# A change to a kernel

A Trainium2 kernel in raw Bass. Each change is traced through the code before it is run; then its result is given, and at the end why.

## The inputs

From the reference program:

~~~python
D_MODEL = 1024
BATCH = 1
SEQ = 256
DEPTH = 2
GRID_W = 64
CTX_LEN = 256
N_MIXERS = 2
N_CONV_LAYERS = (DEPTH + 1) // 2
N_ATTN_LAYERS = DEPTH // 2
CONV_CH = D_MODEL
CONV_WIDTH = 31
CONV_PAD = CONV_WIDTH // 2
HEAD_DIM = 64
N_HEADS = D_MODEL // HEAD_DIM
N_KV_HEADS = N_HEADS // 4
GROUP = N_HEADS // N_KV_HEADS
Q_DIM = N_HEADS * HEAD_DIM
KV_DIM = N_KV_HEADS * HEAD_DIM
WINDOW = 128
BLOCK = 128
ROPE_THETA = 10000.0
ROPE_PAIRS = HEAD_DIM // 4
N_EXPERTS = 16
N_GROUPS = 4
EXPERTS_PER_GROUP = N_EXPERTS // N_GROUPS
TOP_K = 2
D_EXPERT = D_MODEL // 2
EPS = 1e-6
NEG_INF = -1e30
kernel_name = "hybrid_conv_swa_moe_diffusion_block"
_drawn_inputs = setup_inputs
def setup_inputs(seed: int = 0) -> dict:
    key = jax.random.key(seed)
    ks = jax.random.split(key, 25)
    def nrm(k, shape, scale):
        return jax.random.normal(k, shape, jnp.float32) * scale
    d, f = D_MODEL, D_EXPERT
    return {
        "x": nrm(ks[0], (BATCH, SEQ, d), 1.0),
        "c": nrm(ks[1], (BATCH, d), 1.0),
        "ctx": nrm(ks[2], (BATCH, CTX_LEN, d), 1.0),
        "c_ctx": nrm(ks[3], (d,), 1.0),
        "w_mod": nrm(ks[4], (DEPTH, d, 6 * d), 0.5 * d ** -0.5),
        "b_mod": nrm(ks[5], (DEPTH, 6 * d), 0.02),
        "norm1_g": 1.0 + nrm(ks[6], (DEPTH, d), 0.02),
        "norm2_g": 1.0 + nrm(ks[7], (DEPTH, d), 0.02),
        "conv_w_pw1": nrm(ks[8], (N_CONV_LAYERS, d, 2 * CONV_CH), d ** -0.5),
        "conv_b_pw1": nrm(ks[9], (N_CONV_LAYERS, 2 * CONV_CH), 0.02),
        "conv_w_dw": nrm(ks[10], (N_CONV_LAYERS, CONV_WIDTH, CONV_CH), CONV_WIDTH ** -0.5),
        "conv_b_dw": nrm(ks[11], (N_CONV_LAYERS, CONV_CH), 0.02),
        "conv_ln_g": 1.0 + nrm(ks[12], (N_CONV_LAYERS, CONV_CH), 0.02),
        "conv_ln_b": nrm(ks[13], (N_CONV_LAYERS, CONV_CH), 0.02),
        "conv_w_pw2": nrm(ks[14], (N_CONV_LAYERS, CONV_CH, d), CONV_CH ** -0.5),
        "conv_b_pw2": nrm(ks[15], (N_CONV_LAYERS, d), 0.02),
        "attn_w_qkv": nrm(ks[16], (N_ATTN_LAYERS, d, Q_DIM + 2 * KV_DIM), d ** -0.5),
        "attn_w_o": nrm(ks[17], (N_ATTN_LAYERS, Q_DIM, d), Q_DIM ** -0.5),
        "attn_sink": nrm(ks[18], (N_ATTN_LAYERS, N_HEADS), 1.0),
        "router_w": nrm(ks[19], (d, N_EXPERTS), d ** -0.5),
        "router_b": nrm(ks[20], (N_EXPERTS,), 0.01),
        "moe_w_gate": nrm(ks[21], (DEPTH, N_EXPERTS, d, f), d ** -0.5),
        "moe_w_up": nrm(ks[22], (DEPTH, N_EXPERTS, d, f), d ** -0.5),
        "moe_w_down": nrm(ks[23], (DEPTH, N_EXPERTS, f, d), f ** -0.5),
        "final_g": 1.0 + nrm(ks[24], (d,), 0.02),
    }
def setup_inputs(seed=0):
    import zlib
    import numpy as np
    out = dict(_drawn_inputs(seed))
    spreads = {}
    factors = {'norm1_g': 5.793,
     'conv_b_pw1': 4.241,
     'conv_b_dw': 3.925,
     'conv_ln_g': 5.039,
     'conv_ln_b': 6.082,
     'conv_b_pw2': 2.725,
     'attn_sink': 8.0,
     'final_g': 2.852}
    for name, (base, spread) in spreads.items():
        noise = np.random.default_rng([zlib.crc32(name.encode()), seed]).standard_normal(out[name].shape)
        drawn = base * np.exp(spread * noise) if base else spread * noise
        out[name] = jnp.asarray(drawn.astype(out[name].dtype))
    for name, factor in factors.items():
        out[name] = (out[name] * factor).astype(out[name].dtype)
    return out
~~~

## The kernel

This version passes the check below. Parts that the changes do not touch are left out, as marked.

~~~python
import numpy as np
import concourse.bass as bass
from concourse import mybir
from contextlib import ExitStack
FP32 = mybir.dt.float32
I32 = mybir.dt.int32
ALU = mybir.AluOpType
ACT = mybir.ActivationFunctionType
AX = mybir.AxisListType
P = 128
D = 1024
KD = D // P
SEQ, CTX = 256, 256
NT = (SEQ + CTX) // P
NX = SEQ // P
HALF = 512
TAPS, PAD = 31, 15
HD, NH, NKV, GROUP = 64, 16, 4, 4
WINDOW = 128
GRID_W, ROPE_PAIRS, THETA = 64, 16, 10000.0
NE, NG, EPG = 16, 4, 4
F = 512
EPS = 1e-6
BIG = 1e30
TILE = 64
NTOK = (NT * P, NX * P)
MAXJ = tuple(n // TILE for n in NTOK)
ROWS = (NE + (2 * NTOK[0] - NE) // TILE) * TILE + TILE
ROOM = ROWS + MAXJ[0] * TILE
MOD_THIRD = 2048
DMA_CREDIT = 16
CREDIT = 1
SLOTS, SLOTW = 3, 3 * D * F // P
RING = ((0, 1, 2), (1, 0, 2))
KV_BANKS = ((2, 4), (3, 6), (0, 0), (1, 2))
Q_BANKS = ((0, 0, 1), (0, 1, 3), (1, 0, 5), (1, 1, 7))
FIRST_ORDER = (1, 2, 3, 0)
def shape_constants():
    i = np.arange(P)
    ident = np.eye(P)
    before = (i[:, None] < i[None, :]) * 1.0
# ... lines 42 to 58 left out
    def __init__(self, eng, sem, base=0):
        self.eng, self.sem, self.base, self.n = eng, sem, base, 0
    def step(self, ins):
        self.n += 1
        ins.then_inc(self.sem, 1)
        self.eng.wait_ge(self.sem, self.base + self.n)
def backbone(nc, x, c, ctx_in, c_ctx, w_mod, b_mod, norm1_g, norm2_g, w_pw1, b_pw1, w_dw, b_dw, ln_g, ln_b,
             w_pw2, b_pw2, w_qkv, w_o, sink, router_w, router_b, w_gate, w_up, w_down, final_g,
             small_c, mask_c, out):
    mod_d = nc.dram_tensor("mod_d", [6, 2, MOD_THIRD], FP32, kind="Internal").ap()
    xs_d = nc.dram_tensor("xs_d", [ROOM, D], FP32, kind="Internal").ap()
    x_src = [x[0, t * P:(t + 1) * P, :] for t in range(NX)] + [ctx_in[0, t * P:(t + 1) * P, :] for t in range(NX)]
    es = ExitStack()
    with es:
        def sb(name, shape, dt=FP32):
            return es.enter_context(nc.sbuf_tensor(name, shape, dt))
        def sem(name):
            return es.enter_context(nc.semaphore(name))
        W = sb("W", [P, SLOTS * SLOTW])
        R = W[:, 0:24576]
        V = W[:, 24576:32768]
        P1 = W[:, 32768:36864]
        E = sb("E", [P, 2048])
        P2 = sb("P2", [P, 4096])
        xr = sb("xr", [P, NT, D])
        small = sb("small", [P, 3 * P + NX * 2 * HD + NE + NG])
        ident, before, ones = small[:, 0:P], small[:, P:2 * P], small[:, 2 * P:3 * P]
        rope = small[:, 3 * P:3 * P + NX * 2 * HD].rearrange("p (t s d) -> p t s d", t=NX, s=2)
        down_e = small[:, 3 * P + NX * 2 * HD:3 * P + NX * 2 * HD + NE]
        down_g = small[:, 3 * P + NX * 2 * HD + NE:3 * P + NX * 2 * HD + NE + NG]
        cT = sb("cT", [P, 2, KD])
        cs = sb("cs", [P, KD, 32])
        vpad = sb("vpad", [P, 2, 2, SEQ + 2 * PAD])
        sg = sb("sg", [P, HALF])
        odd_sum = sb("odd_sum", [P, HALF])
        par = sb("par", [P, 2 * KD + KD + KD + KD + 2 * KD])
        b1_c = par[:, 0:2 * KD].rearrange("p (h m) -> p h m", h=2)
        bdw_c, lng_c, lnb_c = (par[:, (2 + i) * KD:(3 + i) * KD] for i in range(3))
        n1_c = par[:, 5 * KD:7 * KD].rearrange("p (l m) -> p l m", l=2)
        wdw = sb("wdw", [P, TAPS, KD])
        rw = sb("rw", [P, KD, NE])
        rb = sb("rb", [P, NE])
        sink_b = sb("sink_b", [P, NH])
        eps_t = sb("eps_t", [P, 1])
        spare = sb("spare", [P, 16])
        mod1 = sb("mod1", [P, 2, 2, 2, KD])
        A1 = sb("A1", [P, 2, 2, KD])
        zrow = sb("zrow", [P, HALF])
        ssq = sb("ssq", [P, NT])
        rstd = sb("rstd", [P, NT])
# ... lines 109 to 122 left out
        more = sb("more", [P, NE + 4], I32)
        first = sb("first", [P, NE + 4], I32)
        stat = sb("stat", [P, NX, 4, NH])
        mx = sb("mx", [P, 2])
        bank = [es.enter_context(nc.psum_tensor(f"bank{i}", [P, HALF], FP32)) for i in range(8)]
        pw1 = R[:, 0:16384].rearrange("p (j h c m) -> p j h c m", j=KD, h=2, m=KD)
        pw2 = R[:, 16384:24576].rearrange("p (m n) -> p m n", m=KD)
        mod0_w = [R[:, 16384 + MOD_THIRD * k:16384 + MOD_THIRD * (k + 1)] for k in range(4)] + \
                 [V[:, MOD_THIRD * k:MOD_THIRD * (k + 1)] for k in range(4)]
        modk_w = [V[:, MOD_THIRD * q:MOD_THIRD * (q + 1)] for q in range(4)] + [E[:, :]]
        hT0 = P1[:, :].rearrange("p (j t) -> p j t", j=KD)
        xn0 = P2[:, :].rearrange("p (t d) -> p t d", t=NT)
        u = P2[:, :].rearrange("p (m t) -> p m t", m=KD)
        modb = P1[:, 0:5 * HALF].rearrange("p (q n) -> p q n", q=5)
# ... lines 137 to 148 left out
        X = [P2[:, HALF * i:HALF * (i + 1)] for i in range(3)] + [E[:, 3 * HALF:4 * HALF]]
        XT = [P2[:, HALF * (3 + i):HALF * (4 + i)].rearrange("p (j h s) -> p j h s", j=4, h=2) for i in range(3)]
        H = [P2[:, 3072 + 256 * i:3072 + 256 * (i + 1)] for i in range(2)]
        HT = [P2[:, 3584 + 256 * i:3584 + 256 * (i + 1)].rearrange("p (j h s) -> p j h s", j=2, h=2) for i in range(2)]
        Y = [E[:, HALF * i:HALF * (i + 1)] for i in range(3)]
# ... lines 154 to 162 left out
        qT = E[:, :].rearrange("p (j t) -> p j t", j=KD)
        Sm = [R[:, 8192 + HALF * i:8192 + HALF * (i + 1)] for i in range(2)]
        Pm = [R[:, 9216 + HALF * i:9216 + HALF * (i + 1)] for i in range(2)]
        PT = [R[:, 10240 + HALF * i:10240 + HALF * (i + 1)] for i in range(2)]
        mask = R[:, 11264:12288].rearrange("p (b n) -> p b n", b=NX)
        o_t = P2[:, 0:2048].rearrange("p (t n) -> p t n", t=NX)
        oT = P2[:, 2048:4096].rearrange("p (j t) -> p j t", j=KD)
        fin_b = Vb[:, 7, :]
        G1n, B2n, A2n, G2n, n2n = (Vb[:, i, :] for i in range(5))
        c_in, cs_zero, cs_ready = sem("c_in"), sem("cs_zero"), sem("cs_ready")
        x_in = [sem(f"x_in{t}") for t in range(NT)]
        small_in, par_in = sem("small_in"), sem("par_in")
        modb_zero, modb_in = sem("modb_zero"), sem("modb_in")
        mod0_in = [sem(f"mod0_in{i}") for i in range(4)]
        pw1_in, pw2_in = sem("pw1_in"), sem("pw2_in")
        modk_in = [sem(f"modk_in{i}") for i in range(3)]
        mod_used = sem("mod_used")
        mod_done = sem("mod_done")
        mod_row = sem("mod_row")
        mod_out, mods_out = sem("mod_out"), sem("mods_out")
        mod1_in, A1_ready = sem("mod1_in"), sem("A1_ready")
        vec_in, A2_ready = sem("vec_in"), sem("A2_ready")
        ssq_done, sqrt_done, xn_ready = sem("ssq_done"), sem("sqrt_done"), sem("xn_ready")
        xT_ps, hT_act, hT_dve = sem("xT_ps"), sem("hT_act"), sem("hT_dve")
        vpad_zero = sem("vpad_zero")
        g_ps, a_ps, sg_ready, v_ready, conv_done = sem("g_ps"), sem("a_ps"), sem("sg_ready"), sem("v_ready"), sem("conv_done")
        pw1_used, sum_ps, mean_ready = sem("pw1_used"), sem("sum_ps"), sem("mean_ready")
        dif_ready, sq_ready, sq_used, var_ps = sem("dif_ready"), sem("sq_ready"), sem("sq_used"), sem("var_ps")
        std_ready, z_ready, y_ready = sem("std_ready"), sem("z_ready"), sem("y_ready")
# ... lines 192 to 197 left out
        L = range(2)
        S2 = range(2)
        def sems(name):
            return [sem(f"{name}{s}") for s in S2]
# ... lines 202 to 210 left out
        USES = [[len(range(RING[0].index(s), NE, SLOTS)) * l for s in range(SLOTS)] for l in range(2)]
        PAIRS = NE // 2
# ... lines 213 to 226 left out
        def row(v, n):
            return v.partition_broadcast(n)
# ... lines 229 to 232 left out
        def _(sp):
            for i in range(4):
                for k in (2 * i, 2 * i + 1):
                    sp.dma_start(mod0_w[k], w_mod[0].rearrange("(p k) n -> p k n", k=KD)[:, k, 0:MOD_THIRD]).then_inc(mod0_in[i], 16)
            sp.dma_start(R[:, 0:16384], w_pw1[0].rearrange("(p j) n -> p (j n)", j=KD)).then_inc(pw1_in, 16)
            sp.wait_ge(mod_done, 1)
            with sp.Fori(0, KD) as k:
                w_k = [w_mod[l].rearrange("(p k) n -> k p n", k=KD) for l in L]
                sp.wait_ge(mod_used, k * 3 + CREDIT)
                sp.dma_start(V[:, 0:4096], w_k[0][bass.ds(k, 1), :, MOD_THIRD:3 * MOD_THIRD].rearrange("k p n -> (k p) n")).then_inc(modk_in[0], 16)
                sp.wait_ge(mod_used, k * 3 + CREDIT)
                sp.dma_start(V[:, 4096:8192], w_k[1][bass.ds(k, 1), :, 0:2 * MOD_THIRD].rearrange("k p n -> (k p) n")).then_inc(modk_in[1], 16)
                sp.dma_start(E[:, :], w_k[1][bass.ds(k, 1), :, 2 * MOD_THIRD:3 * MOD_THIRD].rearrange("k p n -> (k p) n")).then_inc(modk_in[2], 16)
            sp.dma_start(R[:, 16384:24576], w_pw2[0].rearrange("(p m) n -> p (m n)", m=KD)).then_inc(pw2_in, 16)
            extra = sp.alloc_register("further_sp")
            sp.reg_mov(extra, 0)
            def count(e, l):
                sp.reg_add(extra, extra, sp.value_load(more[0:1, bass.ds(e, 1)], min_val=0, max_val=MAXJ[l] - 1))
            def moe_weights(l):
                def load(w, e, dst, signal):
                    sp.dma_start(dst.rearrange("p (h n) -> p h n", h=2), w[bass.ds(e, 1)].rearrange("e p h n -> (e p) h n")).then_inc(signal, 16)
                def gate(e, slot):
                    load(wg_v[l], e, ring[slot][:, 0:4096], gu_in[slot])
                def up(e, slot):
                    load(wu_v[l], e, ring[slot][:, 4096:8192], gu_in[slot])
                def down(e, slot):
                    load(wd_v[l], e, ring[slot][:, 8192:12288], d_in[slot])
# ... lines 260 to 310 left out
                sp.wait_ge(out_ready, t + 1)
                sp.dma_start(out[0, t * P:(t + 1) * P, :], xr[:, t, :]).then_inc(out_done, 16)
            sp.wait_ge(out_done, 16 * NX)
        @block.gpsimd
        def _(pool):
            further = pool.alloc_register("further_pool")
            pool.reg_mov(further, 0)
            nc.gpsimd.memset(cs[:, :, :], 0.0).then_inc(cs_zero, 1)
            nc.gpsimd.memset(eps_t[:, :], EPS).then_inc(cs_zero, 1)
            nc.gpsimd.memset(modb[:, 0, :], 0.0).then_inc(modb_zero, 1)
            nc.gpsimd.memset(vpad[:, :, :, :], 0.0).then_inc(vpad_zero, 1)
            nc.gpsimd.memset(more[:, :], 0).then_inc(vpad_zero, 1)
            nc.gpsimd.memset(first[:, :], 0).then_inc(vpad_zero, 1)
            for i in range(2):
                nc.gpsimd.memset(cum[i][:, :], 0.0).then_inc(vpad_zero, 1)
            nc.gpsimd.memset(zrow[:, :], 0.0).then_inc(xs_zero_src, 1)
            pool.dma_start(small[:, :], small_c).then_inc(small_in, 16)
            credits = [signal for signal in (v_ready, *h_ready, *ht_ready, *y_ready_m, ov["gu"], ov["y_ps"], ov["y"], mod_used)]
            for i, signal in enumerate(credits):
                nc.gpsimd.memset(spare[0:1, i:i + 1], 0.0).then_inc(signal, CREDIT)
            def bias_rows(slot0, third):
                for g in range(4):
                    src = b_mod[third // 3:third // 3 + 1, (third % 3) * MOD_THIRD + g * HALF:(third % 3) * MOD_THIRD + (g + 1) * HALF]
                    pool.dma_start(modb[32 * g:32 * g + 2, slot0, :], src.broadcast_to([2, HALF])).then_inc(modb_in, 16)
            pool.wait_ge(modb_zero, 1)
            bias_rows(0, 0)
            for i, signal in enumerate((*y_out, ov["out"])):
                pool.dma_start(spare[0:1, 12 + i:13 + i], small_c[0:1, 0:1]).then_inc(signal, DMA_CREDIT)
            loads = [(b1_c, b_pw1[0].rearrange("(h p m) -> p h m", h=2, m=KD)), (bdw_c, b_dw[0].rearrange("(p m) -> p m", m=KD)),
                     (lng_c, ln_g[0].rearrange("(p m) -> p m", m=KD)), (lnb_c, ln_b[0].rearrange("(p m) -> p m", m=KD)),
                     (n1_c, norm1_g.rearrange("l (p m) -> p l m", m=KD)),
                     (wdw[:, :, :], w_dw[0].rearrange("k (p m) -> p k m", m=KD)),
                     (rw[:, :, :], router_w.rearrange("(p m) e -> p m e", m=KD)),
                     (rb[:, :], row(router_b, P)), (sink_b[:, :], row(sink[0], P))]
            for dst, src in loads:
                pool.dma_start(dst, src).then_inc(par_in, 16)
            until = pool.alloc_register("until")
            def wait_count(signal, count):
                pool.reg_mov(until, count)
                pool.wait_ge(routed, 1)
                pool.wait_ge(signal, until)
            def shift_scale(l):
                pool.dma_start(mod1[:, l].rearrange("p r v j -> p (r v) j"),
                               mod_d[3 * l].rearrange("r (v p j) -> p (r v) j", v=2, j=KD)).then_inc(mod1_in, 16)
            pool.wait_ge(mod_out, 64)
            shift_scale(0)
            pool.wait_ge(xs_zero_src, 1)
            pool.wait_ge(v_ready, 2 + CREDIT)
            pool.dma_start(xs_d[0:ROWS, :].rearrange("(p a) (b n) -> p (a b) n", p=P, n=HALF),
                           zrow[:, :].unsqueeze(1).to_broadcast([P, ROWS // P * 2, HALF])).then_inc(xs_zero, 16)
            pool.wait_ge(pw1_used, 1)
            nc.gpsimd.memset(modb[:, :, :], 0.0).then_inc(modb_zero, 1)
            pool.wait_ge(modb_zero, 2)
            for third in range(1, 6):
                bias_rows(third - 1, third)
            pool.wait_ge(mod_row, 2)
            for g in range(4):
                pool.dma_start(mod_d[1:6, :, g * HALF:(g + 1) * HALF].rearrange("q r n -> r q n"), modb[32 * g:32 * g + 2, :, :]).then_inc(mods_out, 16)
            pool.wait_ge(mods_out, 64)
            shift_scale(1)
            vecs = [(G1b, 1, 0), (B2b, 1, D), (A2b, 2, 0)]
            for dst, third, off in vecs:
                for r in range(2):
                    pool.dma_start(dst[r], row(mod_d[third, r, off:off + D], P)).then_inc(vec_in, 16)
            pool.dma_start(n2b, row(norm2_g[0], P)).then_inc(vec_in, 16)
            pool.dma_start(b2b, row(b_pw2[0], P)).then_inc(vec_in, 16)
            def moe_rows(l):
# ... lines 378 to 385 left out
                pool.wait_ge(scattered, 32 * (nt if l == 0 else NT + NX))
                def load_rows(dst, at, signal):
                    for h in range(2):
                        pool.dma_start(dst[h * TILE:(h + 1) * TILE, :], xs_d[bass.ds(at, TILE), h * HALF:(h + 1) * HALF]).then_inc(signal, 16)
                def store_rows(src, at, signal):
                    for h in range(2):
                        pool.dma_start(xs_d[bass.ds(at, TILE), h * HALF:(h + 1) * HALF], src[h * TILE:(h + 1) * TILE, :]).then_inc(signal, 16)
                def start_of(e):
                    return pool.value_load(first[0:1, bass.ds(e, 1)], min_val=0, max_val=ROWS - TILE)
                def further_of(e):
                    return pool.value_load(more[0:1, bass.ds(e, 1)], min_val=0, max_val=MAXJ[l] - 1)
                def further_rows(e, s):
                    with pool.If(further_of(e) > 0):
                        load_rows(X[2 + s], pool.snap(start_of(e) + TILE), further_x[s])
# ... lines 400 to 425 left out
                if l == 0:
                    for r in range(2):
                        pool.dma_start(G2b[r], row(mod_d[2, r, D:2 * D], P)).then_inc(vec_in, 16)
                    for dst, src in [(G1n, mod_d[4, 0, 0:D]), (B2n, mod_d[4, 0, D:2 * D]), (A2n, mod_d[5, 0, 0:D]),
                                     (n2n, norm2_g[1])]:
                        pool.dma_start(dst, row(src, P)).then_inc(vec1_in, 16)
                else:
                    pool.dma_start(G2n, row(mod_d[5, 0, D:2 * D], P)).then_inc(fin_in, 16)
                    pool.dma_start(fin_b, row(final_g, P)).then_inc(fin_in, 16)
                for s in S2:
# ... lines 436 to 444 left out
            moe_rows(0)
            moe_rows(1)
        @block.scalar
        def _(act):
            further = act.alloc_register("further_act")
            act.reg_mov(further, 0)
            order = Order(act, act_order)
            for r, v in ((0, c[0]), (1, c_ctx)):
                act.dma_start(cT[:, r, :], v.rearrange("(p j) -> p j", j=KD)).then_inc(c_in, 16)
            for t in range(NT):
                act.dma_start(xr[:, t, :], x_src[t]).then_inc(x_in[t], 16)
            act.wait_ge(c_in, 32)
            act.wait_ge(cs_zero, 2)
            nc.scalar.activation(cs[:, :, 0:2].rearrange("p j r -> p r j"), cT[:, :, :], ACT.Silu).then_inc(cs_ready, 1)
            for t in range(NT):
                act.wait_ge(x_in[t], 16)
                nc.scalar.activation(xn0[:, t, :], xr[:, t, :], ACT.Square, accum_out=ssq[:, t:t + 1]).then_inc(ssq_done, 1)
            act.wait_ge(ssq_done, NT)
            nc.scalar.activation(rstd[:, :], ssq[:, :], ACT.Sqrt, bias=eps_t[:, 0:1], scale=1.0 / D).then_inc(sqrt_done, 1)
            act.wait_ge(mod_row, 1)
            for g in range(4):
                act.dma_start(mod_d[0, :, g * HALF:(g + 1) * HALF], modb[32 * g:32 * g + 2, 0, :]).then_inc(mod_out, 16)
            def modulated(l, hT, t, n):
                act.wait_ge(xT_ps, n)
                for j in range(KD // 2):
                    last = nc.scalar.activation(hT[:, j, t * P:(t + 1) * P], bank[2 * t][:, j * P:(j + 1) * P],
                                                ACT.Identity, bias=mod1[:, l, t // NX, 0, j:j + 1], scale=A1[:, l, t // NX, j:j + 1])
                last.then_inc(hT_act, 1)
            act.wait_ge(A1_ready, 1)
            for n, t in enumerate(FIRST_ORDER):
                modulated(0, hT0, t, n + 1)
            act.wait_ge(par_in, 16 * 9)
            with act.Fori(0, KD) as m:
                act.wait_ge(g_ps, m + 1)
                act.wait_ge(v_ready, m + CREDIT)
                nc.scalar.activation(sg[:, :], bank[6][:, :], ACT.Sigmoid, bias=b1_c[:, 1, bass.ds(m, 1)]).then_inc(sg_ready, 1)
            act.wait_ge(sum_ps, 1)
            nc.scalar.activation(mean, bank[7][:, :], ACT.Copy, scale=1.0 / D).then_inc(mean_ready, 1)
            sq = [sq0, sg[:, :]]
            for m in range(KD):
                act.wait_ge(dif_ready, m + 1)
# ... lines 486 to 493 left out
            def second_norm(l, ts, base):
# ... lines 495 to 499 left out
                for n, t in enumerate(ts):
                    act.wait_ge(h2T_ps, base + n + 1)
                    for half in range(2):
                        last = nc.scalar.activation(h2T[l][:, 4 * half:4 * half + 4, t * P:(t + 1) * P],
                                                    bank[2 * t + half][:, :].rearrange("p (j t) -> p j t", j=4), ACT.Copy)
                    last.then_inc(h2T_ready, 1)
                nt = len(ts)
# ... lines 507 to 529 left out
            def combine_act(t, n):
                b = t % 2
                act.wait_ge(got[b], 32 * n)
                nc.scalar.activation(comb[:, 2 * b, :], comb[:, 2 * b, :], ACT.Copy, scale=wt[:, 0, t:t + 1]).then_inc(scaled, 1)
            second_norm(0, range(NT), 0)
            moe_act(0)
            for t in range(NT):
# ... lines 537 to 540 left out
                nc.scalar.activation(rstd[:, t:t + 1], ssq[:, t:t + 1], ACT.Sqrt, bias=eps_t[:, 0:1], scale=1.0 / D).then_inc(sqrt_done, 1)
                act.wait_ge(A1_ready, 2)
                modulated(1, hT1, t, NT + t + 1)
            for n, (t, b) in enumerate(KV_BANKS):
# ... lines 545 to 552 left out
            def probs(n):
                b, h = n // NH, n % NH
                act.wait_ge(s_ready, n + 1)
                if n >= 2:
                    act.wait_ge(pT_ps, n - 1)
                nc.scalar.activation(Pm[n % 2], Sm[n % 2], ACT.Exp, bias=stat[:, b, 1, h:h + 1],
                                     accum_out=stat[:, b, 0, h:h + 1]).then_inc(p_ready, 1)
            def probs_T(n):
                act.wait_ge(pT_ps, n + 1)
                if n >= 2:
                    act.wait_ge(o_ps, n - 1)
                nc.scalar.activation(PT[n % 2], bank[4 + 2 * (n % 2)][:, :], ACT.Copy).then_inc(pT_ready, 1)
# ... lines 565 to 577 left out
            for t in range(NX):
# ... lines 579 to 582 left out
                nc.scalar.activation(rstd[:, t:t + 1], ssq[:, t:t + 1], ACT.Sqrt, bias=eps_t[:, 0:1], scale=1.0 / D).then_inc(sqrt_done, 1)
        @block.tensor
        def _(pe):
            further = pe.alloc_register("further_pe")
            pe.reg_mov(further, 0)
            further_par = [pe.alloc_register(f"further_pe{s}") for s in S2]
            for s in S2:
                pe.reg_mov(further_par[s], 0)
            def transposes(dst, srcs, signal):
                for i, src in enumerate(srcs):
                    last = nc.tensor.transpose(dst[:, i * P:(i + 1) * P], src, ident)
                last.then_inc(signal, 1)
            def rows_T(t, rows, signal):
                v = rows.rearrange("p (c j) -> p j c", j=KD)
                for j in range(KD):
                    last = nc.tensor.transpose(bank[2 * t + j // 4][:, (j % 4) * P:(j % 4 + 1) * P], v[:, j, :], ident)
                last.then_inc(signal, 1)
            pe.wait_ge(small_in, 16)
            for n, t in enumerate(FIRST_ORDER[:3]):
                pe.wait_ge(xn_ready, n + 1)
                rows_T(t, xn0[:, t, :], xT_ps)
            pe.wait_ge(cs_ready, 1)
            for k in range(KD):
                pe.wait_ge(mod0_in[k // 2], 32)
                for g in range(4):
                    last = nc.tensor.matmul(bank[0][32 * g:32 * g + 32, :], cs[:, k, :], mod0_w[k][:, g * HALF:(g + 1) * HALF],
                                            start=(k == 0), stop=(k == KD - 1))
            last.then_inc(mod_done, 1)
            pe.wait_ge(mod_row, 1)
            pe.wait_ge(xn_ready, NT)
            rows_T(0, xn0[:, 0, :], xT_ps)
            pe.wait_ge(hT_act, NT)
            pe.wait_ge(hT_dve, NT)
            pe.wait_ge(pw1_in, 16)
            for m in range(KD):
                for half, b, signal in ((1, 6, g_ps), (0, 5, a_ps)):
                    if m and half:
                        pe.wait_ge(sg_ready, m)
                    elif m:
                        pe.wait_ge(v_ready, m + CREDIT)
                    for j in range(KD):
                        last = nc.tensor.matmul(bank[b][:, :], pw1[:, j, half, :, m], hT0[:, j, :], start=(j == 0), stop=(j == KD - 1))
                    last.then_inc(signal, 1)
                for q in range(5):
                    pe.wait_ge(modk_in[(0, 0, 1, 1, 2)[q]], 16 * (m + 1))
                    for g in range(4):
                        last = nc.tensor.matmul(bank[q][32 * g:32 * g + 32, :], cs[:, m, :], modk_w[q][:, g * HALF:(g + 1) * HALF],
                                                start=(m == 0), stop=(m == KD - 1))
                    if q in (1, 3, 4):
                        last.then_inc(mod_used, 1)
                if m:
                    pe.wait_ge(conv_done, m)
                    last = nc.tensor.matmul(bank[7][:, :], ones, u[:, m - 1, :], start=(m == 1), stop=False)
                if m == KD - 1:
                    last.then_inc(pw1_used, 1)
            pe.wait_ge(conv_done, KD)
            nc.tensor.matmul(bank[7][:, :], ones, u[:, KD - 1, :], start=False, stop=True).then_inc(sum_ps, 1)
            for m in range(KD):
                pe.wait_ge(sq_ready, m + 1)
                last = nc.tensor.matmul(bank[7][:, :], ones, [sq0, sg[:, :]][m % 2], start=(m == 0), stop=(m == KD - 1))
                last.then_inc(sq_used if m < KD - 1 else var_ps, 1)
            def project(lhs, rhs, ts):
                for t in ts:
                    for half in range(2):
                        for j in range(KD):
                            last = nc.tensor.matmul(bank[2 * t + half][:, :], lhs[:, j, t * P:(t + 1) * P],
                                                    rhs[:, j, half * HALF:(half + 1) * HALF], start=(j == 0), stop=(j == KD - 1))
                    last.then_inc(mix_ps, 1)
# ... lines 651 to 667 left out
            def gate_up(s, slot, xt, signal):
                for h in range(2):
                    for j in range(4):
                        for fh in range(2):
                            last = nc.tensor.matmul(bank[s][TILE * fh:TILE * (fh + 1), :].rearrange("p (g f) -> p g f", g=2), XT[xt][:, j, h, :],
                                                    gu_w[slot][:, :, 4 * h + j, fh * 256:(fh + 1) * 256], start=(h + j == 0), stop=(h + j == 4))
                last.then_inc(signal, 1)
            def down(s, slot, signal):
                for h in range(2):
                    for j in range(2):
                        for nh in range(2):
                            last = nc.tensor.matmul(bank[2 + s][TILE * nh:TILE * (nh + 1), :], HT[s][:, j, h, :],
                                                    d_w[slot][:, 2 * h + j, nh * HALF:(nh + 1) * HALF], start=(h + j == 0), stop=(h + j == 2))
                last.then_inc(signal, 1)
            def x_T(i, s, signal):
                transposes(bank[4 + s], [X[i].rearrange("p (c j) -> p j c", j=4)[:, j, :] for j in range(4)], signal)
            def h_T(s, signal):
                transposes(bank[6 + s], [H[s].rearrange("p (c j) -> p j c", j=2)[:, j, :] for j in range(2)], signal)
            def moe(l):
# ... lines 687 to 734 left out
                pe.wait_ge(y_ready_m[1], PAIRS * (l + 1) + CREDIT)
                nc.tensor.transpose(bank[6][:, 0:P], ident, ident).then_inc(moe_done[l], 1)
            pe.wait_ge(y_ready, KD)
            pe.wait_ge(mod_row, 2)
            pe.wait_ge(pw2_in, 16)
            project(u, pw2, range(NT))
# ... lines 741 to 748 left out
            for t, b, n0 in [(t, b, 2) for t, b in KV_BANKS] + [(t, b, h) for t, h, b in Q_BANKS]:
                for j in range(KD):
                    last = nc.tensor.matmul(bank[b][:, :], hT1[:, j, t * P:(t + 1) * P], wqkv[:, j, n0 * HALF:(n0 + 1) * HALF],
                                            start=(j == 0), stop=(j == KD - 1))
                last.then_inc(proj_ps, 1)
# ... lines 754 to 760 left out
            pe.wait_ge(qT_ready, 4)
            def scores(n):
                b, h = n // NH, n % NH
                r = (h % 2) * HD
                if n >= 2:
                    pe.wait_ge(s_ready, n - 1)
                nc.tensor.matmul(bank[2 * (n % 2)][:, :], qT[r:r + HD, h // 2, b * P:(b + 1) * P], kT[r:r + HD, h // GROUP, :],
                                 start=True, stop=True).then_inc(s_ps, 1)
            def values(n):
                b, h = n // NH, n % NH
                pe.wait_ge(pT_ready, n + 1)
                at = bank[4 * b + 1 + 2 * (h // 8)][:, (h % 8) * HD:(h % 8 + 1) * HD]
                for k in range(4):
                    last = nc.tensor.matmul(at, PT[n % 2][:, k * P:(k + 1) * P], vv[:, k, (h // GROUP) * HD:(h // GROUP + 1) * HD],
                                            start=(k == 0), stop=(k == 3))
                last.then_inc(o_ps, 1)
            scores(0)
            for n in range(NX * NH):
                if n + 1 < NX * NH:
                    scores(n + 1)
                if n:
                    values(n - 1)
                pe.wait_ge(p_ready, n + 1)
                if n >= 2:
                    pe.wait_ge(pT_ready, n - 1)
                transposes(bank[4 + 2 * (n % 2)], [Pm[n % 2][:, k * P:(k + 1) * P] for k in range(4)], pT_ps)
            values(NX * NH - 1)
            for t in range(NX):
                for h in range(2):
                    pe.wait_ge(o_ready, 2 * t + h + 1)
                    transposes(bank[4 * t + 2 * h + 1], [o_t[:, t, (4 * h + i) * P:(4 * h + i + 1) * P] for i in range(4)], oT_ps)
            pe.wait_ge(oT_ready, 4)
            pe.wait_ge(wo_in, 16)
            project(oT, wo, range(NX))
            router(1, range(NX), NT)
            moe(1)
        @block.vector
        def _(dve):
            further = dve.alloc_register("further_dve")
            dve.reg_mov(further, 0)
            order = Order(dve, dve_order)
            step = order.step
            V_ = nc.vector
            dve.wait_ge(sqrt_done, 1)
            step(V_.reciprocal(rstd[:, :], rstd[:, :]))
            for t in FIRST_ORDER:
                V_.tensor_scalar(xn0[:, t, :], xr[:, t, :], rstd[:, t:t + 1], None, ALU.mult).then_inc(xn_ready, 1)
            dve.wait_ge(mod_done, 1)
            dve.wait_ge(modb_in, 64)
            V_.tensor_tensor(modb[:, 0, :], bank[0][:, :], modb[:, 0, :], ALU.add).then_inc(mod_row, 1)
            def scale_1(l):
                dve.wait_ge(mod1_in, 16 * (l + 1))
                V_.scalar_tensor_tensor(A1[:, l], mod1[:, l, :, 1, :], 1.0, n1_c[:, l:l + 1, :].to_broadcast([P, 2, KD]),
                                        ALU.add, ALU.mult).then_inc(A1_ready, 1)
                dve.wait_ge(A1_ready, l + 1)
            dve.wait_ge(par_in, 16 * 9)
            scale_1(0)
            def modulated(l, hT, t, n):
                dve.wait_ge(xT_ps, n)
                for j in range(KD // 2, KD):
                    last = V_.tensor_scalar(hT[:, j, t * P:(t + 1) * P], bank[2 * t + 1][:, (j - 4) * P:(j - 3) * P],
                                            A1[:, l, t // NX, j:j + 1], mod1[:, l, t // NX, 0, j:j + 1], ALU.mult, ALU.add)
                last.then_inc(hT_dve, 1)
            for n, t in enumerate(FIRST_ORDER):
                modulated(0, hT0, t, n + 1)
            dve.wait_ge(vpad_zero, 1)
            with dve.Fori(0, KD // 2) as mm:
                for b in range(2):
                    m = 2 * mm + b
                    dve.wait_ge(a_ps, m + 1)
                    dve.wait_ge(sg_ready, m + 1)
                    V_.scalar_tensor_tensor(vpad[:, b, :, PAD:PAD + SEQ], bank[5][:, :].rearrange("p (s t) -> p s t", s=2),
                                            b1_c[:, 0, bass.ds(m, 1)], sg[:, :].rearrange("p (s t) -> p s t", s=2), ALU.add, ALU.mult).then_inc(v_ready, 1)
                    dve.wait_ge(v_ready, m + 1 + CREDIT)
                    um = u[:, bass.ds(m, 1), :].rearrange("p m (s t) -> p (m s) t", s=2)
                    sums, taps_done = (um, odd_sum[:, :].rearrange("p (s t) -> p s t", s=2)), m * TAPS
                    V_.tensor_scalar(sums[0], vpad[:, b, :, 0:SEQ], wdw[:, 0, bass.ds(m, 1)], bdw_c[:, bass.ds(m, 1)], ALU.mult, ALU.add).then_inc(conv_order, 1)
                    V_.tensor_scalar(sums[1], vpad[:, b, :, 1:1 + SEQ], wdw[:, 1, bass.ds(m, 1)], None, ALU.mult).then_inc(conv_order, 1)
                    for k in range(2, TAPS):
                        dve.wait_ge(conv_order, taps_done + k - 1)
                        V_.scalar_tensor_tensor(sums[k % 2], vpad[:, b, :, k:k + SEQ], wdw[:, k, bass.ds(m, 1)], sums[k % 2], ALU.mult, ALU.add).then_inc(conv_order, 1)
                    dve.wait_ge(conv_order, taps_done + TAPS)
                    V_.tensor_tensor(sums[0], sums[0], sums[1], ALU.add).then_inc(conv_done, 1)
                    dve.wait_ge(conv_done, m + 1)
            dve.wait_ge(conv_done, KD)
            dve.wait_ge(mean_ready, 1)
            for m in range(KD):
                V_.tensor_tensor(u[:, m, :], u[:, m, :], mean, ALU.subtract).then_inc(dif_ready, 1)
            dve.wait_ge(modb_in, 64 * 6)
            for q in range(5):
                last = V_.tensor_tensor(modb[:, q, :], bank[q][:, :], modb[:, q, :], ALU.add)
            last.then_inc(mod_row, 1)
            dve.wait_ge(std_ready, 1)
            step(V_.reciprocal(rs, rs))
            for m in range(KD):
                V_.tensor_tensor(u[:, m, :], u[:, m, :], rs, ALU.mult).then_inc(z_ready, 1)
            scale_1(1)
            dve.wait_ge(vec_in, 16 * 8)
# ... lines 859 to 862 left out
            def residual(l, t, n, G1):
                dve.wait_ge(mix_ps, n)
                for half in range(2):
                    cols = slice(half * HALF, (half + 1) * HALF)
                    if l == 0:
                        step(V_.tensor_tensor(h2[:, t, cols], bank[2 * t + half][:, :], b2b[:, cols], ALU.add))
                        step(V_.tensor_tensor(h2[:, t, cols], h2[:, t, cols], G1[:, cols], ALU.mult))
                    else:
                        step(V_.tensor_tensor(h2[:, t, cols], bank[2 * t + half][:, :], G1[:, cols], ALU.mult))
                V_.tensor_tensor(xr[:, t, :], xr[:, t, :], h2[:, t, :], ALU.add).then_inc(mix_read, 1)
            def second_norm(t, n, A2, B2):
                dve.wait_ge(sqrt2_done, n)
                step(V_.reciprocal(rstd[:, t:t + 1], rstd[:, t:t + 1]))
                step(V_.scalar_tensor_tensor(h2[:, t, :], xr[:, t, :], rstd[:, t:t + 1], A2, ALU.mult, ALU.mult))
                V_.tensor_tensor(h2[:, t, :], h2[:, t, :], B2, ALU.add).then_inc(h2_ready, 1)
            def route(l, nt):
                def e3(x):
                    return x[:, 0:nt, :]
                def g4(x):
                    return x[:, 0:nt, :].rearrange("p t (g e) -> p t g e", g=NG)
                def over_e(x):
                    return x.unsqueeze(2).to_broadcast([P, nt, NE])
# ... lines 885 to 899 left out
                def first_max(out, vals, n, desc, tmp):
                    wide = [P, nt, n]
                    mt = m1[:, 0:nt]
                    step(V_.tensor_reduce(mt, vals, AX.X, ALU.max))
                    step(V_.tensor_tensor(tmp, vals, mt.unsqueeze(2).to_broadcast(wide), ALU.is_equal))
                    step(V_.tensor_tensor(tmp, tmp, desc.unsqueeze(1).to_broadcast(wide), ALU.mult))
                    step(V_.tensor_reduce(mt, tmp, AX.X, ALU.max))
                    step(V_.tensor_tensor(out, mt.unsqueeze(2).to_broadcast(wide), desc.unsqueeze(1).to_broadcast(wide), ALU.is_equal))
# ... lines 908 to 940 left out
                def xt_copy(i, s):
                    return V_.tensor_copy(XT[i].rearrange("p j h s -> p (j h s)"), bank[4 + s][:, :])
# ... lines 943 to 966 left out
            def combine(l, t, n, G2):
                b = t % 2
                dve.wait_ge(scaled, n)
                step(V_.scalar_tensor_tensor(comb[:, 2 * b + 1, :], comb[:, 2 * b + 1, :], wt[:, 1, t:t + 1], comb[:, 2 * b, :], ALU.mult, ALU.add))
                step(V_.tensor_tensor(comb[:, 2 * b + 1, :], comb[:, 2 * b + 1, :], G2, ALU.mult))
                V_.tensor_tensor(xr[:, t, :], xr[:, t, :], comb[:, 2 * b + 1, :], ALU.add).then_inc(comb_done, 1)
# ... lines 973 to 980 left out
            for t in range(NT):
# ... lines 982 to 985 left out
                modulated(1, hT1, t, NT + t + 1)
            def rotated(dst, raw, n, t, copies):
                a, b = rt[:, 0:n * HD], rt[:, n * HD:2 * n * HD] if copies else None
                cos = rope[:, t, 0, :].unsqueeze(1).to_broadcast([P, n, HD])
# ... lines 990 to 1017 left out
            for n in range(NX * NH):
# ... lines 1019 to 1024 left out
                V_.tensor_scalar(stat[:, b, 1, h:h + 1], mx[:, n % 2:n % 2 + 1], sink_b[:, h:h + 1], -1.0, ALU.max, ALU.mult).then_inc(s_ready, 1)
            dve.wait_ge(s_ready, NX * NH)
            V_.tensor_tensor(stat[:, :, 2, :], stat[:, :, 1, :], sink_b[:, :].unsqueeze(1).to_broadcast([P, NX, NH]), ALU.add).then_inc(sinkarg, 1)
            dve.wait_ge(sinkexp, 1)
            step(V_.tensor_tensor(stat[:, :, 3, :], stat[:, :, 0, :], stat[:, :, 2, :], ALU.add))
            step(V_.reciprocal(stat[:, :, 3, :], stat[:, :, 3, :]))
            dve.wait_ge(o_ps, NX * NH)
            for t in range(NX):
                for h in range(2):
                    V_.tensor_tensor(o_t[:, t, h * HALF:(h + 1) * HALF].rearrange("p (k d) -> p k d", d=HD),
                                     bank[4 * t + 1 + 2 * h][:, :].rearrange("p (k d) -> p k d", d=HD),
                                     stat[:, t, 3, 8 * h:8 * h + 8].unsqueeze(2).to_broadcast([P, 8, HD]), ALU.mult).then_inc(o_ready, 1)
            for t in range(NX):
                residual(1, t, NT + t + 1, G1n)
# ... lines 1039 to 1047 left out
_INS = ["x", "c", "ctx", "c_ctx", "w_mod", "b_mod", "norm1_g", "norm2_g", "conv_w_pw1", "conv_b_pw1", "conv_w_dw",
        "conv_b_dw", "conv_ln_g", "conv_ln_b", "conv_w_pw2", "conv_b_pw2", "attn_w_qkv", "attn_w_o", "attn_sink",
        "router_w", "router_b", "moe_w_gate", "moe_w_up", "moe_w_down", "final_g"]
def kernel(**inputs):
    import concourse.bacc as bacc
    from concourse.bass_utils import run_bass_kernel_spmd
    nc = bacc.Bacc("TRN2", target_bir_lowering=False, num_devices=1)
    small_c, mask_c = shape_constants()
    arrays = {f"in_{name}": np.ascontiguousarray(inputs[name]) for name in _INS}
    arrays["small_c"], arrays["mask_c"] = small_c, mask_c
    args = [nc.dram_tensor(name, a.shape, mybir.dt.from_np(a.dtype), kind="ExternalInput").ap() for name, a in arrays.items()]
    args.append(nc.dram_tensor("result", (1, SEQ, D), FP32, kind="ExternalOutput").ap())
    backbone(nc, *args)
    r = run_bass_kernel_spmd(nc, [arrays], core_ids=[0])
    return r.results[0]["result"]
~~~

## The check

Each version is built for the chip and then run in the instruction-level simulator with its race detector on. The run must end, and the outputs must be finite and agree with the reference within bounds. A version can fail by a data race, a semaphore race, a deadlock, NaN or inf, wrong values, a read of memory that it has not written, or a refusal by the build. The simulator fills memory that was never written with NaN and refuses most reads of bytes that still belong to an earlier tile.

## Change 1, to the kernel above

~~~diff
--- before.py
+++ after.py
@@ -91,10 +91,11 @@
         vpad = sb("vpad", [P, 2, 2, SEQ + 2 * PAD])
         sg = sb("sg", [P, HALF])
         odd_sum = sb("odd_sum", [P, HALF])
-        par = sb("par", [P, 2 * KD + KD + KD + KD + 2 * KD])
+        par = sb("par", [P, 9 * KD])
         b1_c = par[:, 0:2 * KD].rearrange("p (h m) -> p h m", h=2)
         bdw_c, lng_c, lnb_c = (par[:, (2 + i) * KD:(3 + i) * KD] for i in range(3))
         n1_c = par[:, 5 * KD:7 * KD].rearrange("p (l m) -> p l m", l=2)
+        bmod_c = par[:, 7 * KD:9 * KD].rearrange("p (v m) -> p v m", v=2)
         wdw = sb("wdw", [P, TAPS, KD])
         rw = sb("rw", [P, KD, NE])
         rb = sb("rb", [P, NE])
@@ -171,7 +172,7 @@
         G1n, B2n, A2n, G2n, n2n = (Vb[:, i, :] for i in range(5))
         c_in, cs_zero, cs_ready = sem("c_in"), sem("cs_zero"), sem("cs_ready")
         x_in = [sem(f"x_in{t}") for t in range(NT)]
-        small_in, par_in = sem("small_in"), sem("par_in")
+        small_in, par_in, first_in = sem("small_in"), sem("par_in"), sem("first_in")
         modb_zero, modb_in = sem("modb_zero"), sem("modb_in")
         mod0_in = [sem(f"mod0_in{i}") for i in range(4)]
         pw1_in, pw2_in = sem("pw1_in"), sem("pw2_in")
@@ -179,7 +180,7 @@
         mod_used = sem("mod_used")
         mod_done = sem("mod_done")
         mod_row = sem("mod_row")
-        mod_out, mods_out = sem("mod_out"), sem("mods_out")
+        mod_cols, mods_out = sem("mod_cols"), sem("mods_out")
         mod1_in, A1_ready = sem("mod1_in"), sem("A1_ready")
         vec_in, A2_ready = sem("vec_in"), sem("A2_ready")
         ssq_done, sqrt_done, xn_ready = sem("ssq_done"), sem("sqrt_done"), sem("xn_ready")
@@ -317,7 +318,6 @@
             pool.reg_mov(further, 0)
             nc.gpsimd.memset(cs[:, :, :], 0.0).then_inc(cs_zero, 1)
             nc.gpsimd.memset(eps_t[:, :], EPS).then_inc(cs_zero, 1)
-            nc.gpsimd.memset(modb[:, 0, :], 0.0).then_inc(modb_zero, 1)
             nc.gpsimd.memset(vpad[:, :, :, :], 0.0).then_inc(vpad_zero, 1)
             nc.gpsimd.memset(more[:, :], 0).then_inc(vpad_zero, 1)
             nc.gpsimd.memset(first[:, :], 0).then_inc(vpad_zero, 1)
@@ -332,13 +332,10 @@
                 for g in range(4):
                     src = b_mod[third // 3:third // 3 + 1, (third % 3) * MOD_THIRD + g * HALF:(third % 3) * MOD_THIRD + (g + 1) * HALF]
                     pool.dma_start(modb[32 * g:32 * g + 2, slot0, :], src.broadcast_to([2, HALF])).then_inc(modb_in, 16)
-            pool.wait_ge(modb_zero, 1)
-            bias_rows(0, 0)
             for i, signal in enumerate((*y_out, ov["out"])):
                 pool.dma_start(spare[0:1, 12 + i:13 + i], small_c[0:1, 0:1]).then_inc(signal, DMA_CREDIT)
-            loads = [(b1_c, b_pw1[0].rearrange("(h p m) -> p h m", h=2, m=KD)), (bdw_c, b_dw[0].rearrange("(p m) -> p m", m=KD)),
+            loads = [(bdw_c, b_dw[0].rearrange("(p m) -> p m", m=KD)),
                      (lng_c, ln_g[0].rearrange("(p m) -> p m", m=KD)), (lnb_c, ln_b[0].rearrange("(p m) -> p m", m=KD)),
-                     (n1_c, norm1_g.rearrange("l (p m) -> p l m", m=KD)),
                      (wdw[:, :, :], w_dw[0].rearrange("k (p m) -> p k m", m=KD)),
                      (rw[:, :, :], router_w.rearrange("(p m) e -> p m e", m=KD)),
                      (rb[:, :], row(router_b, P)), (sink_b[:, :], row(sink[0], P))]
@@ -352,15 +349,13 @@
             def shift_scale(l):
                 pool.dma_start(mod1[:, l].rearrange("p r v j -> p (r v) j"),
                                mod_d[3 * l].rearrange("r (v p j) -> p (r v) j", v=2, j=KD)).then_inc(mod1_in, 16)
-            pool.wait_ge(mod_out, 64)
-            shift_scale(0)
             pool.wait_ge(xs_zero_src, 1)
             pool.wait_ge(v_ready, 2 + CREDIT)
             pool.dma_start(xs_d[0:ROWS, :].rearrange("(p a) (b n) -> p (a b) n", p=P, n=HALF),
                            zrow[:, :].unsqueeze(1).to_broadcast([P, ROWS // P * 2, HALF])).then_inc(xs_zero, 16)
             pool.wait_ge(pw1_used, 1)
             nc.gpsimd.memset(modb[:, :, :], 0.0).then_inc(modb_zero, 1)
-            pool.wait_ge(modb_zero, 2)
+            pool.wait_ge(modb_zero, 1)
             for third in range(1, 6):
                 bias_rows(third - 1, third)
             pool.wait_ge(mod_row, 2)
@@ -451,6 +446,10 @@
             order = Order(act, act_order)
             for r, v in ((0, c[0]), (1, c_ctx)):
                 act.dma_start(cT[:, r, :], v.rearrange("(p j) -> p j", j=KD)).then_inc(c_in, 16)
+            for dst, src in ((bmod_c, b_mod[0, 0:MOD_THIRD].rearrange("(v p j) -> p v j", v=2, j=KD)),
+                             (n1_c, norm1_g.rearrange("l (p m) -> p l m", m=KD)),
+                             (b1_c, b_pw1[0].rearrange("(h p m) -> p h m", h=2, m=KD))):
+                act.dma_start(dst, src).then_inc(first_in, 16)
             for t in range(NT):
                 act.dma_start(xr[:, t, :], x_src[t]).then_inc(x_in[t], 16)
             act.wait_ge(c_in, 32)
@@ -461,9 +460,6 @@
                 nc.scalar.activation(xn0[:, t, :], xr[:, t, :], ACT.Square, accum_out=ssq[:, t:t + 1]).then_inc(ssq_done, 1)
             act.wait_ge(ssq_done, NT)
             nc.scalar.activation(rstd[:, :], ssq[:, :], ACT.Sqrt, bias=eps_t[:, 0:1], scale=1.0 / D).then_inc(sqrt_done, 1)
-            act.wait_ge(mod_row, 1)
-            for g in range(4):
-                act.dma_start(mod_d[0, :, g * HALF:(g + 1) * HALF], modb[32 * g:32 * g + 2, 0, :]).then_inc(mod_out, 16)
             def modulated(l, hT, t, n):
                 act.wait_ge(xT_ps, n)
                 for j in range(KD // 2):
@@ -473,7 +469,7 @@
             act.wait_ge(A1_ready, 1)
             for n, t in enumerate(FIRST_ORDER):
                 modulated(0, hT0, t, n + 1)
-            act.wait_ge(par_in, 16 * 9)
+            act.wait_ge(first_in, 16 * 3)
             with act.Fori(0, KD) as m:
                 act.wait_ge(g_ps, m + 1)
                 act.wait_ge(v_ready, m + CREDIT)
@@ -609,6 +605,17 @@
                                             start=(k == 0), stop=(k == KD - 1))
             last.then_inc(mod_done, 1)
             pe.wait_ge(mod_row, 1)
+            for v in range(2):
+                for half in range(2):
+                    g = 2 * v + half
+                    grp = slice(32 * g, 32 * g + 32)
+                    for j in range(KD):
+                        col = (v * KD + j) * 2
+                        last = nc.tensor.matmul(bank[0][64 * half:64 * half + 64, col:col + 2],
+                                                modb[grp, 0, :].rearrange("p (c j) -> p j c", j=KD)[:, j, :], ident[grp, 32 * g:32 * g + 2],
+                                                start=True, stop=True)
+            last.then_inc(mod_cols, 1)
+            pe.wait_ge(A1_ready, 1)
             pe.wait_ge(xn_ready, NT)
             rows_T(0, xn0[:, 0, :], xT_ps)
             pe.wait_ge(hT_act, NT)
@@ -775,15 +782,16 @@
                                             start=(k == 0), stop=(k == 3))
                 last.then_inc(o_ps, 1)
             scores(0)
+            scores(1)
             for n in range(NX * NH):
-                if n + 1 < NX * NH:
-                    scores(n + 1)
                 if n:
                     values(n - 1)
                 pe.wait_ge(p_ready, n + 1)
                 if n >= 2:
                     pe.wait_ge(pT_ready, n - 1)
                 transposes(bank[4 + 2 * (n % 2)], [Pm[n % 2][:, k * P:(k + 1) * P] for k in range(4)], pT_ps)
+                if n + 2 < NX * NH:
+                    scores(n + 2)
             values(NX * NH - 1)
             for t in range(NX):
                 for h in range(2):
@@ -806,14 +814,17 @@
             for t in FIRST_ORDER:
                 V_.tensor_scalar(xn0[:, t, :], xr[:, t, :], rstd[:, t:t + 1], None, ALU.mult).then_inc(xn_ready, 1)
             dve.wait_ge(mod_done, 1)
-            dve.wait_ge(modb_in, 64)
-            V_.tensor_tensor(modb[:, 0, :], bank[0][:, :], modb[:, 0, :], ALU.add).then_inc(mod_row, 1)
+            V_.tensor_copy(modb[:, 0, :], bank[0][:, :]).then_inc(mod_row, 1)
+            dve.wait_ge(mod_cols, 1)
+            dve.wait_ge(first_in, 16 * 3)
+            step(V_.tensor_tensor(mod1[:, 0], bank[0][:, 0:4 * KD].rearrange("p (v j r) -> p r v j", v=2, r=2),
+                                  bmod_c.unsqueeze(1).to_broadcast([P, 2, 2, KD]), ALU.add))
             def scale_1(l):
-                dve.wait_ge(mod1_in, 16 * (l + 1))
+                if l:
+                    dve.wait_ge(mod1_in, 16)
                 V_.scalar_tensor_tensor(A1[:, l], mod1[:, l, :, 1, :], 1.0, n1_c[:, l:l + 1, :].to_broadcast([P, 2, KD]),
                                         ALU.add, ALU.mult).then_inc(A1_ready, 1)
                 dve.wait_ge(A1_ready, l + 1)
-            dve.wait_ge(par_in, 16 * 9)
             scale_1(0)
             def modulated(l, hT, t, n):
                 dve.wait_ge(xT_ps, n)
@@ -824,6 +835,7 @@
             for n, t in enumerate(FIRST_ORDER):
                 modulated(0, hT0, t, n + 1)
             dve.wait_ge(vpad_zero, 1)
+            dve.wait_ge(par_in, 16 * 7)
             with dve.Fori(0, KD // 2) as mm:
                 for b in range(2):
                     m = 2 * mm + b
@@ -846,7 +858,7 @@
             dve.wait_ge(mean_ready, 1)
             for m in range(KD):
                 V_.tensor_tensor(u[:, m, :], u[:, m, :], mean, ALU.subtract).then_inc(dif_ready, 1)
-            dve.wait_ge(modb_in, 64 * 6)
+            dve.wait_ge(modb_in, 64 * 5)
             for q in range(5):
                 last = V_.tensor_tensor(modb[:, q, :], bank[q][:, :], modb[:, q, :], ALU.add)
             last.then_inc(mod_row, 1)
~~~

### Trace

1. Hunks in diff order.
- `par` grows from 7*KD to 9*KD; new view `bmod_c` on columns 56..71.
- New semaphore `first_in`; `mod_out` is replaced by `mod_cols`.
- GpSimd loses the memset of `modb[:, 0, :]`, `bias_rows(0, 0)`, the `b1_c` and `n1_c` loads, the `mod_out` wait and `shift_scale(0)`; its `modb_zero` wait becomes 1.
- ScalarE gains three DMAs on `first_in`, loses the `mod_row` wait and the stores to `mod_d[0]`, and waits on `first_in` in place of `par_in`.
- PE gains 32 small matmuls into bank 0, a `mod_cols` increment and a wait on `A1_ready`.
- PE's `scores` calls move.
- VectorE copies bank 0 to `modb`, builds `mod1[:, 0]` from bank 0, and its waits on `mod1_in`, `par_in` and `modb_in` are recounted.

2. Space and counts. `par` grows by 16 floats, 64 bytes per partition. `loads` now holds bdw, lng, lnb, wdw, rw, rb and sink: seven, so 16*7 is the full count. `first_in` has three DMAs and is awaited at 48. `modb_in` gets 5 thirds * 4 groups * 16 = 320 = 64*5. `mod1_in` gets only `shift_scale(1)`, 16. `modb_zero` has one memset. Each of these DMA waits asks for the whole sum, so no partial completion can satisfy one.

3. Is `modb[:, 0, :]` fully written before PE reads it? The 32-row groups of bank 0 are filled with `cs[:, k, :]`, 32 columns wide, zeroed by memset beyond the two Silu columns. Four groups cover partitions 0..127, and `V_.tensor_copy(modb[:, 0, :], bank[0][:, :])` after `mod_done` copies all of them. PE waits `mod_row` 1. The removed memset is not needed for these bytes.

4. Indices of the new matmuls. `modb[grp, 0, :]` viewed as `(c j)` with j=8 gives c=64, so lhsT is [32, 64] and rhs is `ident[grp, 32g:32g+2]`, [32, 2]. The output is [64, 2], with out[c, r] = modb[32g + r, 8c + j].
- First trip, v=0, half=0, j=0: g=0, partitions 0..63, columns 0..1.
- Middle, v=0, half=1, j=7: g=1, partitions 64..127, columns 14..15.
- Last, v=1, half=1, j=7: g=3, columns 30..31.

The modulation column is 512g + 8c + j = 1024v + 8(64*half + c) + j, which is `(v p j)` with p = 64*half + c. This is the layout that `shift_scale(0)` loaded and that `bmod_c` uses.

5. Legality of these operands. Both inputs start at partition 32g, and the output at 0 or 64. The Trainium skill on the tensor engine allows row and column tile positions at 0/32/64/96. The output is fp32 in one bank. No operand breaks a stated rule.

6. Does each `start=True` spoil earlier columns of bank 0? The Trainium skill's PSUM page says `first_mm` clears bits over the bank and quadrants, not data. Every matmul here is a complete group onto its own columns, so nothing accumulates later onto cleared bits. VectorE reads intact data.

7. Can two row tiles collide in bank 0? Row tile 0 writes quadrants 0-1 for j=0..7, row tile 32 writes quadrants 2-3, then row tile 64 returns to quadrants 0-1. The same PSUM page warns that different row tiles must not write one bank at once, and measured faults for one bank and quadrant, even silent ones at 1-2 columns. Here eight matmuls to the other quadrants stand between the two uses of a quadrant, and matmuls start and complete in program order. At the neighbouring switches, 0 to 32, 32 to 64 and 64 to 96, the quadrants differ. AWS's bank-wide wording would still cover those switches. An overlap is therefore not established, but this stays as residual risk.

8. Bank 0 against VectorE. The copy's read completes before `mod_row` rises, so the PE writes follow it. VectorE's `tensor_tensor` waits `mod_cols`, which is attached to the last matmul, and matmuls complete in order. Next, `rows_T(0)` overwrites bank 0 after `A1_ready` 1; A1 issues only after `step` has waited for the read of bank 0. Ordered.

9. The view `bank[0][:, 0:32]` as `(v j r) -> r v j` reads column (8v + j)*2 + r, matching `col` plus r. Shapes are [P, 2, 2, 8] on all three operands, with `bmod_c` broadcast over r. `mod1` is indexed l, r, v, j: v=0 is the shift used as bias, v=1 the scale used in A1. Only one input lies in PSUM.

10. Aliasing: `modb` is `P1[:, 0:2560]` and `hT0` is all of P1, so `hT0[:, 0]` covers `modb[:, 0]`. Could ScalarE write it while PE reads? ScalarE waits `A1_ready` 1, which follows `mod_cols`. VectorE's own j=4..7 writes lie at columns 2048 onward and also follow. The later GpSimd memset waits `pw1_used`, after all those reads. Closed.

11. Moved parameters. `n1_c` and `bmod_c` are read by VectorE after `first_in` 48. `b1_c` is read by ScalarE after 48 and by VectorE after the same wait. `wdw` and `bdw_c` are read after `par_in` 112. ScalarE no longer waits `par_in`, but its later work waits `dif_ready`, produced after VectorE's wait; PE gets that order through `conv_done`. Lines 486 to 493 and `router` are left out.

12. Removed store: `mod_d[0]` has no reader in print, since `shift_scale` is called only with 1 and `vecs` uses thirds 1 and 2.

13. Does `scores` earlier or later cause deadlock? Old order: s0, s1, T0, s2, v0, T1, s3, v1. New order: s0, s1, T0, s2, then trip 1: v0, T1, s3. The sequences are identical, waits included. At the tail, n=29 issues s31, n=30 issues v29 and T30, and n=31 issues v30 and T31, again as before.

14. Startup cycle? VectorE gives `xn_ready` 4 before anything new; PE's `mod_done` leads to the copy, `mod_row`, `mod_cols`, A1, then PE's `rows_T(0)`. ScalarE's DMAs wait on nothing. The extra `step` raises `dve_order` by one and the object counts it; other uses of that semaphore are left out.

15. Forecast: a pass. The riskiest new access is the set of row-tiled writes into bank 0, answered by in-order matmul completion and by quadrants that alternate; the overwrite of bank 0 is closed by `pe.wait_ge(A1_ready, 1)`. The remaining risk is a builder or simulator rule on row tiles.

Verdict before the run: it passes the check (chance of passing: 80 in 100).

### Result

The version failed with a data race.

~~~text
PsumBankConflict: PSUM bank conflict (core 0): PE WRITE(bank0) and the earlier PE WRITE(bank0) both use PSUM bank 0, partitions 0-31, and nothing orders them: the earlier instruction is PE instruction #64 and engine PE is only synchronized with PE instructions through #56. PSUM collision: two Tensor Engine matmuls from different row tiles (stationary operands at SBUF partitions 0 and 64, tiling mode 32x64) write the same PSUM bank quadrant (partitions 0-63 and 0-63) without ordering. The PE array runs different row tiles of one tiling mode concurrently; on trn2 this is NRT error 1004 (PSUM_COLLISION) at 4 or more fp32 columns per matmul and silently wrong sums at 1-2 columns.
Prior Instruction I-2595 :  PE Matmult out=[dt.float32@bank0_set+14:[[512, 64], [1, 2]]] in=[dt.float32@small_set:[[660, 32], [1, 2]], dt.float32@W_set+32775:[[36864, 32], [8, 64]]] start_tensor_calc=True stop_tensor_calc=True tile_size=(32, 64) tile_position=(0, 0) 
Current Instruction I-2604 :  PE Matmult out=[dt.float32@bank0_set+16:[[512, 64], [1, 2]]] in=[dt.float32@small_set+42304:[[660, 32], [1, 2]], dt.float32@W_set+2392064:[[36864, 32], [8, 64]]] start_tensor_calc=True stop_tensor_calc=True tile_size=(32, 64) tile_position=(64, 0) 
~~~

## Trying a fix

The prior write, `bank0_set+14`, is the j=7 matmul of g=0, PE #64, at `tile_position=(0, 0)`. The current one, `bank0_set+16`, is j=0 of g=2, at `(64, 0)`. Both write partitions 0-63 of bank 0. PE issues 24 transposes and 32 modulation matmuls first, so `mod_row` covers PE through #56 only. The added loop has no wait inside, and step 7 took in-order completion and eight intervening matmuls for the missing order; row tiles run concurrently. The pair g=1 and g=3 repeats the slip on partitions 64-127. The repair tried here makes each row tile wait for the previous one's completion. Waiting at every switch also covers step 7's bank-wide wording and keeps VectorE's single read. `scores` sends row tiles 0 and 64 to banks 0 and 2.

~~~diff
--- before.py
+++ after.py
@@ -610,4 +610,6 @@
                     g = 2 * v + half
                     grp = slice(32 * g, 32 * g + 32)
+                    if g:
+                        pe.wait_ge(mod_cols, g)
                     for j in range(KD):
                         col = (v * KD + j) * 2
@@ -615,5 +617,5 @@
                                                 modb[grp, 0, :].rearrange("p (c j) -> p j c", j=KD)[:, j, :], ident[grp, 32 * g:32 * g + 2],
                                                 start=True, stop=True)
-            last.then_inc(mod_cols, 1)
+                    last.then_inc(mod_cols, 1)
             pe.wait_ge(A1_ready, 1)
             pe.wait_ge(xn_ready, NT)
@@ -816,5 +818,5 @@
             dve.wait_ge(mod_done, 1)
             V_.tensor_copy(modb[:, 0, :], bank[0][:, :]).then_inc(mod_row, 1)
-            dve.wait_ge(mod_cols, 1)
+            dve.wait_ge(mod_cols, 4)
             dve.wait_ge(first_in, 16 * 3)
             step(V_.tensor_tensor(mod1[:, 0], bank[0][:, 0:4 * KD].rearrange("p (v j r) -> p r v j", v=2, r=2),
~~~

Each group of eight matmuls now increments `mod_cols` on its last one, and PE waits for 1, 2 and 3 before the next group, so every row tile starts after the earlier tile's writes. VectorE needs all four increments. PE waits only on work it has already issued, so no cycle arises, and no increment precedes a wait that leaves it uncounted. The remaining risk is a later fault in left-out lines that this stop hid. Chance of passing: 87 in 100.

The patched version passed the check.

The run confirms that waits on `mod_cols` order the row tiles; it was not run on a chip. The patch cures the fault. One wait before g=2 would have ordered both same-quadrant pairs; the waits before g=1 and g=3 serve only the bank-wide wording, and no run tested them alone. The change's own part stays whole, and the printed code shows no other place to mend.

## Why change 1 failed

The rule is in the Trainium skill's PSUM page: software must order different row tiles of one tiling mode that write one bank × quadrant. Before the change the printed writes to bank 0 were matmuls and transposes over all 128 partitions and the even-numbered `scores` matmuls on partitions 0-63, so no two row tiles of one tiling mode wrote it, and the first columns came back through `mod_d`. The page measured silently wrong sums at 1-2 columns, so the hazard is real on a chip, though whether the eight matmuls between always separate the writes is not run.

The trace in hindsight. Step 7 reached the right place and let it go. It said "eight matmuls to the other quadrants stand between the two uses of a quadrant, and matmuls start and complete in program order", and took distance on the queue for an order, while calling the rest residual risk. The page it cited leaves synchronization between row tiles to software. What it had to look for was a wait between g=0 and g=2, and the loop prints none.

Step 5 checked that each tile position was legal but not that positions were compatible with each other. Step 15 then called in-order completion an answer to the risk, though step 7 had left it open. In-order completion serves another purpose: it lets an increment on a group's last matmul stand for the whole group, as step 8 used it. The patched version relies on that too, but adds the wait that turns completion into order.

To carry over. When matmuls on slices of fewer than 128 rows are added, list row tile, tiling mode, bank and output quadrants for each, and treat two different row tiles of one tiling mode on one bank × quadrant as a collision unless a wait for the earlier one's completion or an explicit drain stands between them; matmuls in between are neither.
